# A change to a kernel

A Trainium2 kernel in raw Bass. Each change is traced through the code before it is run; then its result is given, and at the end why.

## The inputs

From the reference program:

~~~python
D_MODEL = 1024
BATCH = 1
SEQ = 256
DEPTH = 1
MLA_HEADS = 8
MLA_Q_RANK = 384
MLA_KV_RANK = 256
MLA_NOPE = 64
MLA_ROPE = 32
MLA_V = 64
MLA_SCALE = 1.0 / math.sqrt(MLA_NOPE + MLA_ROPE)
ROPE_THETA = 10000.0
FOX_HEADS = 8
FOX_DIM = 64
FOX_SCALE = 1.0 / math.sqrt(FOX_DIM)
D_FF = 2816
CONV_WIDTH = 3
BLOCK_Q = 128
EPS = 1e-6
N_ADA = 6
IN_SPLITS = (
    MLA_Q_RANK,
    MLA_KV_RANK,
    MLA_ROPE,
    FOX_HEADS * FOX_DIM,
    FOX_HEADS * FOX_DIM,
    FOX_HEADS * FOX_DIM,
    FOX_HEADS,
    D_MODEL,
    D_MODEL,
)
D_IN = sum(IN_SPLITS)
IN_OFFSETS = tuple(int(v) for v in np.cumsum(IN_SPLITS)[:-1])
D_MIX = D_MODEL
D_CONV = D_MIX // 2
D_ATTN = D_MIX - D_CONV
CONV_GROUPS = 8
HEAD_DIM = 64
V_DIM = 2 * HEAD_DIM
N_HEADS = D_ATTN // V_DIM
Q_WIDTH = N_HEADS * 2 * HEAD_DIM
D_IN_2 = 3 * D_CONV + 2 * Q_WIDTH + N_HEADS * V_DIM
Q_BLOCK = 128
N_EXPERT_GROUPS = 4
EXPERTS_PER_GROUP = 8
TOP_K = 2
D_EXPERT = D_MODEL // 2
_drawn_inputs = setup_inputs
def setup_inputs(seed=0):
    out = dict(first_inputs(seed))
    for name, value in second_inputs(seed + 1).items():
        if name != "x":
            out[name + "_2"] = value
    return out
def setup_inputs(seed=0):
    import zlib
    import numpy as np
    out = dict(_drawn_inputs(seed))
    spreads = {}
    factors = {'q_norm_g': 3.365,
     'kv_norm_g': 2.671,
     'conv_b': 3.641,
     'q_norm_g_2': 2.728,
     'k_norm_g_2': 3.502,
     'lambda_k2_2': 3.998,
     'conv_out_g_2': 11.115,
     'attn_subln_g_2': 12.358,
     'ffn_norm_g_2': 5.17}
    for name, (base, spread) in spreads.items():
        noise = np.random.default_rng([zlib.crc32(name.encode()), seed]).standard_normal(out[name].shape)
        drawn = base * np.exp(spread * noise) if base else spread * noise
        out[name] = __import__('jax').numpy.asarray(drawn.astype(out[name].dtype))
    for name, factor in factors.items():
        out[name] = (out[name] * factor).astype(out[name].dtype)
    return out
~~~

## The kernel

This version passes the check below. Parts that the changes do not touch are left out, as marked.

~~~python
import math
from contextlib import ExitStack
import numpy as np
import concourse.bass as bass
from concourse import mybir
F32 = mybir.dt.float32
F32R = mybir.dt.float32r
I32 = mybir.dt.int32
ALU = mybir.AluOpType
ACT = mybir.ActivationFunctionType
AX_X = mybir.AxisListType.X
P = 128
SEQ = 256
TT = SEQ // P
D = 1024
KD = D // P
EPS = 1e-6
NEG = -1e30
Q_RANK, KV_RANK, ROPE = 384, 256, 32
HEADS = 8
# ... lines 21 to 36 left out
UP_A = 6
TURNS = EXPERTS // PER_IT
LG = GROUPS + EXPERTS
PAIRS = EXPERTS // 2
UNIT = 8 * D_EXP
FIRST_BANKS = (3, 1, 6, 7)
UNITS = 10
PER_PAIR = 6
# ... lines 45 to 55 stand in the diff
                  ("attn_g2", 8), ("conv_w2", 12), ("conv_out_g2", 4), ("subln", 1), ("ffn_g2", 8),
                  ("qg2", 1), ("kg2", 1), ("lam", 4)):
    ROW[_name] = _at
    _at += _n
for _name, _n in (("conv_w0", 2 * FT), ("conv_w1", 2 * FT), ("conv_w2_ff", 2 * FT), ("conv_b", 2 * FT), ("c", KD),
                  ("b_forget", HEADS), ("positions", TT), ("router", KD * LG)):
    ROW[_name] = _at
    _at += _n
N_COLS = _at
XT_BASE = {1: 0, 2: KD, 4: 3 * KD}
SQ_BASE = {0: 0, 1: KD, 2: 2 * KD}
IN_BASE = {0: 0, 1: KD, 3: 2 * KD}
SH_M, SC_M, G_M, SH_F, SC_F, G_F = (i * KD for i in range(6))
# ... lines 69 to 78 stand in the diff
        item(f"ada{third}{i}", 2, 2048, [("w_ada", 2 * i, 2048 * third, 2048)], 0, None, slot)
    o = np.cumsum([0, Q_RANK, KV_RANK + ROPE, 512, 512, 520, 512, 512, 512, 512]).tolist()
# ... lines 81 to 87 stand in the diff
        ada_item(0, i)
    in_item("cq", 0)
    for i in range(2, 4):
# ... lines 91 to 109 stand in the diff
    for j in range(2):
        half_item("wo", j, "w_out", KD, 512, 2 - 2 * j)
    def up_item(j):
# ... lines 113 to 118 stand in the diff
        wide_item(f"dn{j}", "w_down", 4 * j, 4)
    for j in range(UP_A, 11):
        up_item(j)
    for j in range(3, 6):
        wide_item(f"dn{j}", "w_down", 4 * j, min(4, FT - 4 * j))
    for nm, c, acc in (("q2", 3, 0), ("k2", 4, 2), ("v2", 5, 0), ("xc", 0, 2), ("cg", 2, 0), ("bg", 1, 0)):
        item(nm, KD, 512, [("w_in_2", 0, 512 * c, 512)], 2, acc)
    wide_item("w2o_attn", "w_out_2", 4, 4)
# ... lines 127 to 129 left out
    for it in items:
        loaded[it["slot"]] += 16
        it["loaded"] = loaded[it["slot"]]
        it["before"] = last.get(it["slot"])
        last[it["slot"]] = it
        it["c0"] = n_chunk
        n_chunk += len(it["chunks"])
        it["c1"] = n_chunk
        n_ada += not it["chunks"]
        it["ada"] = n_ada
        it["at"] = at
        at += P * it["kn"] * it["n"]
    return items, n_chunk, loaded, at
# ... lines 143 to 150 left out
def build(nc, t, out):
    ctx = ExitStack()
    sems = {}
    def S(name):
        if name not in sems:
            sems[name] = ctx.enter_context(nc.semaphore(name))
        return sems[name]
    def sb(name, shape, dt=F32):
        return ctx.enter_context(nc.sbuf_tensor(name, shape, dt))
    with ctx:
        ps = ctx.enter_context(nc.psum_tensor("ps", [P, 8, 512], F32))
        ring = sb("ring", [P, RING1, SLOT])
        work = sb("work", [P, 2 * SLOT])
        early = sb("early", [P, UNIT])
        with nc.sbuf_tensor("wl", [P, CHUNKS, CHUNK], F32R) as wl:
            pass
        slot6 = sb("slot6", [P, SLOT])
        with nc.sbuf_tensor("wh", [P, CHUNKS, CHUNK], F32R) as wh:
            pass
        slot3 = sb("slot3", [P, SLOT])
# ... lines 171 to 209 left out
        bf_b = colT[:, ROW["b_forget"]:ROW["b_forget"] + HEADS]
# ... lines 211 to 216 left out
        fz = sb("fz", [P, 3, TT, HEADS])
# ... lines 218 to 223 left out
        def slot(i):
            if i < RING1:
                return ring[:, i, :]
            return {EARLY: early[:], 3: slot3[:], 4: work[:, 0:SLOT], 5: work[:, SLOT:2 * SLOT], 6: slot6[:]}[i]
# ... lines 228 to 231 left out
        CKQ = Q_RANK + KV_RANK + ROPE
        cqkv = wc[:, 0:TT * CKQ].rearrange("p (t n) -> p t n", t=TT)
# ... lines 234 to 313 left out
        items, n_chunk, base_loaded, _ = dense_items()
        IT = {it["name"]: it for it in items}
        def slot_view(it):
            return slot(it["slot"])[:, 0:it["kn"] * it["n"]].rearrange("p (k n) -> p k n", n=it["n"])
        def raw_chunk(it, ci):
            k0, kn = it["chunks"][ci]
            return slot(it["slot"])[:, k0 * it["n"]:(k0 + kn) * it["n"]], kn * it["n"]
# ... lines 321 to 327 left out
        def unit(u):
# ... lines 329 to 331 left out
            if i in UNIT_RING:
                return ring[:, IT[UNIT_RING[i]]["slot"], 0:UNIT]
            return {0: early[:], 4: slot7[:], 6: wb[:, 0:UNIT], 8: slot3[:, 0:UNIT], 9: slot6[:, 0:UNIT]}[i]
        def unit_loaded(u, passes):
            i = u % UNITS
            if i == 0:
                name = f"slot{EARLY}_loaded"
            elif i in (1, 2):
                name = f"slot{3 + i}_loaded"
            elif i in UNIT_RING:
                name = f"slot{IT[UNIT_RING[i]]['slot']}_loaded"
# ... lines 343 to 349 left out
        def _(sp):
            sp.dma_start(colT[:], W["cols"]).then_inc(S("cols_loaded"), 16)
            def load_unit(u):
                if u < PER_PASS - 1:
                    sp.dma_start(unit(u), W["experts"][u]).then_inc(unit_loaded(u, 0)[0], 16)
                else:
                    half = UNIT // 2
                    sp.dma_start(unit(u)[:, 0:half], W["experts"][u][:, 0:half]).then_inc(unit_loaded(u, 0)[0], 16)
                    sp.dma_start(unit(u)[:, half:UNIT], W["experts"][u][:, half:UNIT]).then_inc(S("quarter_loaded"), 16)
            for it in items:
                before = it["before"]
                if before and before["chunks"]:
                    sp.wait_ge(S("chunk_low"), before["c1"])
                elif before:
# ... lines 364 to 370 stand in the diff
            sp.wait_ge(S("k2_turned"), 2)
            load_unit(1)
            load_unit(2)
            sp.wait_ge(S("chunk_low"), IT["bg"]["c1"])
            load_unit(3)
            sp.wait_ge(S("chunk_used"), IT["bg"]["c1"])
            load_unit(4)
            sp.wait_ge(S("chunk_low"), IT["w2o_attn"]["c1"])
            load_unit(5)
            sp.wait_ge(S("att_logits"), 2 * HEADS + 2 * N_HEADS2)
            sp.wait_ge(S("mix_low"), N_HEADS2 + 4)
            load_unit(6)
            sp.wait_ge(S("chunk_low"), n_chunk)
            load_unit(7)
            sp.wait_ge(S("chunk_used"), n_chunk)
            load_unit(8)
            load_unit(9)
            def rest_of_pass(used):
                for u in range(UNITS, PER_PASS):
                    sp.wait_ge(S("unit_used"), used + (u - UNITS + 1))
                    load_unit(u)
            rest_of_pass(0)
            sp.wait_ge(S("npass_ready"), 1)
            n = sp.value_load(npass[0:1, 0:1], min_val=1, max_val=SEQ // CAP)
            with sp.If(n > 1):
                with sp.Fori(1, n) as p:
                    used = p * PER_PASS
                    sp.wait_ge(S("unit_used"), used)
# ... lines 399 to 401 left out
            for i in range(6):
                tt, cs = i % 2, (slice(0, 512), slice(512, 768), slice(768, 1024))[i // 2]
                sp.wait_ge(S("y_sum"), n * Y_PASS + max(i - 1, 0))
                sp.dma_start(out_v[:, tt, cs], y_tok[tt][:, cs]).then_inc(S("stored"), 16)
            sp.wait_ge(S("stored"), 96)
        @block.gpsimd
        def _(pool):
            chain = [0]
            def link(ins):
                chain[0] += 1
                ins.then_inc(S("pool_chain"), 1)
                pool.wait_ge(S("pool_chain"), chain[0])
# ... lines 414 to 451 left out
            for i in range(2):
                pool.wait_ge(S("xc_out"), i + 1)
                nc.gpsimd.tensor_tensor(cz[:, 2 * i:2 * i + 2, :], cz[:, 2 * i:2 * i + 2, :],
                                        r12_sq_b.unsqueeze(1).to_broadcast([P, 2, SEQ]), ALU.mult).then_inc(S("xc_scaled"), 1)
# ... lines 456 to 462 left out
        def _(act):
            chain = [0]
            def link(ins):
                chain[0] += 1
                ins.then_inc(S("act_chain"), 1)
                act.wait_ge(S("act_chain"), chain[0])
            def split(name, a=0, b=None):
                it = IT[name]
                for ci in range(a, len(it["chunks"]) if b is None else b):
                    c = it["c0"] + ci
                    if ci == 0:
                        act.wait_ge(S(f"slot{it['slot']}_loaded"), it["loaded"])
                    if c >= CHUNKS:
                        act.wait_ge(S("chunk_used"), c - CHUNKS + 1)
                    src, n = raw_chunk(it, ci)
                    nc.scalar.activation(wh[:, c % CHUNKS, 0:n], src, ACT.Copy).then_inc(S("chunk_high"), 1)
            def done(name):
                act.wait_ge(S("chunk_used"), IT[name]["c1"])
# ... lines 481 to 490 left out
            def norm_high(n, shift, k0=0, k1=KD):
                for k in range(k0, k1):
# ... lines 493 to 495 left out
                    else:
                        ins = nc.scalar.activation(hH[:, k, :], n_t[:, k, :], ACT.Identity, bias=shift[:, k:k + 1])
# ... lines 498 to 506 left out
            split("ckv")
            split("fq", 0, 2)
            act.wait_ge(S("lat_copied"), 4)
            for j, (c0, n) in enumerate(((0, Q_RANK), (Q_RANK, KV_RANK))):
# ... lines 511 to 516 left out
            done("fq")
            for i in range(2):
                nc.scalar.activation(fqT[:, 2 * i:2 * i + 2, :].rearrange("p a b -> p (a b)"), ps[:, IT["fq"]["acc"] + i, :],
                                     ACT.Copy, scale=FOX_SCALE).then_inc(S("fq_out"), 1)
            split("fk", 3)
            split("fv", 0, 3)
            done("fk")
            for i in range(2):
# ... lines 525 to 530 stand in the diff
                act.wait_ge(S("lat_turned"), j // 2 + 1)
# ... lines 532 to 540 stand in the diff
            def uq_out(i):
                for tt in range(TT):
                    nc.scalar.activation(q_tok[:, tt, 4 * i:4 * i + 4, :].rearrange("p h n -> p (h n)"),
                                         ps[:, IT[f"uq{i}"]["acc"] + tt, 0:384], ACT.Copy).then_inc(S("uq_out"), 1)
            def ukv_out(i):
                for tt in range(TT):
                    kv = ps[:, IT[f"ukv{i}"]["acc"] + tt, :].rearrange("p (h n) -> p h n", h=4)
                    nc.scalar.activation(k_tok[:, tt, 4 * i:4 * i + 4, 0:NOPE], kv[:, :, 0:NOPE], ACT.Copy)\
# ... lines 549 to 553 left out
            done("uq1")
# ... lines 555 to 561 left out
            def gate_out(j):
# ... lines 563 to 565 left out
                for i in range(2):
                    nc.scalar.activation(sig[:, 4 * j + 2 * i:4 * j + 2 * i + 2, :].rearrange("p a b -> p (a b)"),
                                         ps[:, IT[f"g{j}"]["acc"] + i, :], ACT.Copy).then_inc(S("gate_out"), 1)
# ... lines 569 to 574 left out
            def exps(a):
                act.wait_ge(S("att_max"), a + 1)
                for tt, (c0, n) in enumerate(((0, P), (P, 2 * P))):
                    v = prob_of(a)[:, c0:c0 + n]
                    nc.scalar.activation(v, v, ACT.Exp, bias=nmax[:, a % 4, tt:tt + 1],
# ... lines 580 to 592 left out
            for a in range(N1):
                if a in GATE_STEPS:
                    split_gate(split, GATE_STEPS.index(a) + CHUNKS - 1)
# ... lines 596 to 626 left out
            def conv_first(j):
# ... lines 628 to 630 left out
                for m in range(4):
                    tile = 2 * j + m if m < 2 else FT + 2 * j + m - 2
                    nc.scalar.activation(conv[:, j % 2, m, :], ps[:, IT[f"up{j}"]["acc"] + m // 2, 256 * (m % 2):256 * (m % 2) + 256],
                                         ACT.Identity, scale=colT[:, ROW["conv_w2_ff"] + tile:ROW["conv_w2_ff"] + tile + 1],
                                         bias=colT[:, ROW["conv_b"] + tile:ROW["conv_b"] + tile + 1]).then_inc(S("conv_1"), 1)
# ... lines 636 to 639 left out
            def ff_high(j):
                act.wait_ge(S("act_f"), j + 1)
                if j >= UP_A:
                    act.wait_ge(S("chunk_used"), IT["dn2"]["c1"])
# ... lines 644 to 684 left out
            for tt in range(TT):
                nc.scalar.activation(v2[:, tt, :], ps[:, IT["v2"]["acc"] + tt, :], ACT.Copy, scale=r12[:, tt:tt + 1])\
# ... lines 687 to 689 left out
            nc.scalar.activation(lam[:, 2:4], ps[:, 0, 0:2], ACT.Exp).then_inc(S("lam_steps"), 1)
# ... lines 691 to 697 left out
            for i in range(2):
                nc.scalar.activation(cz[:, 2 * i:2 * i + 2, :].rearrange("p a b -> p (a b)"), ps[:, IT["xc"]["acc"] + i, :],
# ... lines 700 to 798 left out
            with act.Fori(0, n) as p:
# ... lines 800 to 803 left out
                for tt in range(TT):
                    ins = nc.scalar.activation(gexp[:, tt, :], gtmp[:, tt, :], ACT.Exp, scale=rstd[:, tt:tt + 1])
                ins.then_inc(S("g_exp"), 1)
                act.wait_ge(S("e_shift"), 1)
                for tt in range(TT):
                    ins = nc.scalar.activation(ed_e[:, tt:tt + 1], ed[:, tt:tt + 1], ACT.Exp, scale=rstd[:, tt:tt + 1])
# ... lines 810 to 841 left out
                act.wait_ge(S("unit_used"), p * PER_PASS + PER_PASS)
                nc.scalar.activation(eH[:, 768:1024], ps[:, 2, 0:256], ACT.Copy).then_inc(S("e_high"), 1)
        @block.tensor
        def _(pe):
            def mm(o_, l, r, start, stop):
                return nc.tensor.matmul(o_, l, r, start=start, stop=stop, skip_group_check=True)
            def chunk(name, ci, xh, xl, by_token, banks=None, first=True, last=True, ready=None):
# ... lines 849 to 855 stand in the diff
                for kk in range(kn):
                    k = k0 + kk
                    if ready is not None:
                        pe.wait_ge(S(ready[0]), ready[1][k])
                    st, sp_ = first and k == 0, last and k == it["kn"] - 1
                    h = wh[:, c % CHUNKS, kk * n:(kk + 1) * n]
                    l = wl[:, c % CHUNKS, kk * n:(kk + 1) * n]
# ... lines 863 to 877 stand in the diff
                            o_ = ps[:, b0 + m // 2, 256 * (m % 2):256 * (m % 2) + 256]
                            mm(o_, h[:, cs], xh[:, k, :], st and m % 2 == 0, False)
                            mm(o_, h[:, cs], xl[:, k, :], False, False)
                            ins = mm(o_, l[:, cs], xh[:, k, :], False, sp_)
                ins.then_inc(S("chunk_used"), 1)
            def linear(name, xh, xl, by_token, banks=None, first=True, last=True, ready=None):
                for ci in range(len(IT[name]["chunks"])):
                    chunk(name, ci, xh, xl, by_token, banks, first, last, ready)
            def ada_part(third, i):
                it = IT[f"ada{third}{i}"]
                pe.wait_ge(S(f"slot{it['slot']}_loaded"), it["loaded"])
# ... lines 889 to 894 left out
                ins.then_inc(S("ada_used"), 1)
# ... lines 896 to 909 left out
            def norm_spread(ready, count, src, bank, c0=0):
                pe.wait_ge(S(ready), count)
                for tt in range(TT):
                    ins = mm(ps[:, bank, c0 + tt * P:c0 + tt * P + P], src[:, tt:tt + 1].to_broadcast([P, P]), ident[:],
# ... lines 914 to 922 left out
            for i in range(2, 4):
                ada_part(0, i)
            ada_turn(0)
            linear("cq", hH, hL, True, ready=("norm_in", [IN_BASE[0] + k + 1 for k in range(KD)]))
            linear("ckv", hH, hL, True)
            pe.wait_ge(S("lat_copied"), 2)
            linear("fq", hH, hL, False)
# ... lines 930 to 941 stand in the diff
                    ins = nc.tensor.transpose(ps[:, 4 + j // 2, 256 * (j % 2) + P * tt:256 * (j % 2) + P * tt + P], src, ident[:])
                if j % 2 or j == 4:
                    ins.then_inc(S("lat_turned"), 1)
            ada_part(1, 2)
            pe.wait_ge(S("fk_out"), 2)
            linear("uq0", aH, aL, True, ready=("lat_low", [1, 2, 3]))
            pe.wait_ge(S("logf_steps"), 3)
            logf = fz[:, 2]
            mm(ps[:, 6, 256:264], tri, logf[:, 0, :], False, True)
            mm(ps[:, 6, 264:272], ones, logf[:, 0, :], False, False)
            mm(ps[:, 6, 264:272], tri, logf[:, 1, :], False, True).then_inc(S("f_cum"), 1)
            pe.wait_ge(S("lat_low"), 5)
            for r in (0, 64):
                mm(ps[r:r + 8, 5, 0:256], logf[:, 0, :], tri_ones[:], True, False)
            for r in (0, 64):
                ins = mm(ps[r:r + 8, 5, 128:256], logf[:, 1, :], tri, False, True)
            ins.then_inc(S("f_cum"), 1)
            pe.wait_ge(S("fv_out"), 2)
            linear("uq1", aH, aL, True)
            pe.wait_ge(S("uq_out"), 2)
            linear("ukv0", aH[:, 3:5], aL[:, 3:5], True)
            ada_part(1, 3)
# ... lines 964 to 983 left out
            def fox_scores(a):
                if a >= 2:
                    pe.wait_ge(S("att_in"), a)
                for tt, (c0, n) in enumerate(((0, P), (P, 2 * P))):
# ... lines 988 to 990 left out
                    for i in range(2):
                        r = slice(64 * i, 64 * i + HEADS)
                        ins = mm(ps[:, 2 + i, c0:c0 + n], ident[r, 64 * i + a + i:64 * i + a + i + 1].to_broadcast([HEADS, P]),
# ... lines 994 to 1060 left out
            it = IT["wo1"]
            c = it["c0"] + 3
            pe.wait_ge(S("chunk_low"), c + 1)
            for m in range(4):
                o_ = ps[:, it["acc"] + m // 2, 256 * (m % 2):256 * (m % 2) + 256]
                for kk in range(2):
                    h = wh[:, c % CHUNKS, kk * it["n"] + m * P:kk * it["n"] + m * P + P]
                    l = wl[:, c % CHUNKS, kk * it["n"] + m * P:kk * it["n"] + m * P + P]
                    mm(o_, h, hH[:, 6 + kk, :], False, False)
                    mm(o_, h, hL[:, 6 + kk, :], False, False)
                    ins = mm(o_, l, hH[:, 6 + kk, :], False, kk == 1)
# ... lines 1072 to 1092 left out
            it = IT["dn5"]
            pe.wait_ge(S("chunk_low"), it["c1"])
            for m in range(KD):
                o_ = ps[:, 4 + m // 2, 256 * (m % 2):256 * (m % 2) + 256]
                for kk in range(2):
                    h = wh[:, (it["c0"] + kk) % CHUNKS, m * P:m * P + P]
                    l = wl[:, (it["c0"] + kk) % CHUNKS, m * P:m * P + P]
                    mm(o_, h, aH[:, 8 + kk, :], False, False)
                    mm(o_, h, aL[:, 8 + kk, :], False, False)
                    ins = mm(o_, l, aH[:, 8 + kk, :], False, kk == 1)
# ... lines 1103 to 1202 left out
            it = IT["w2o_attn"]
            c = it["c0"]
            pe.wait_ge(S("chunk_low"), c + 1)
            pe.wait_ge(S("mix_low"), 1)
            for m in (4, 5, 6, 7, 0, 1, 2, 3):
# ... lines 1208 to 1210 left out
                o_ = ps[:, m // 2, 256 * (m % 2):256 * (m % 2) + 256]
                mm(o_, wh[:, c % CHUNKS, cs], aH[:, 4, :], m % 2 == 0, False)
                mm(o_, wh[:, c % CHUNKS, cs], aL[:, 4, :], False, False)
                ins = mm(o_, wl[:, c % CHUNKS, cs], aH[:, 4, :], False, False)
# ... lines 1215 to 1229 left out
            for m in range(4):
                for tt in range(TT):
                    for g in range(2):
                        c0 = 8 * tt + 2 * m + g
                        ins = mm(ps[64 * g:64 * g + 64, 6 + m // 2, 256 * (m % 2) + P * tt:256 * (m % 2) + P * tt + P],
                                 rstd[:, c0:c0 + 1].to_broadcast([P, 64]), ident[:], tt == 0 and m % 2 == 0, True)
# ... lines 1236 to 1249 left out
            it = IT["w2o_conv"]
            c = it["c0"] + 3
            pe.wait_ge(S("chunk_low"), c + 1)
            pe.wait_ge(S("mix_low"), 8)
            for m in range(KD):
                cs = slice(m * P, m * P + P)
                o_ = ps[:, m // 2, 256 * (m % 2):256 * (m % 2) + 256]
                mm(o_, wh[:, c % CHUNKS, cs], aH[:, 3, :], False, False)
                mm(o_, wh[:, c % CHUNKS, cs], aL[:, 3, :], False, False)
                ins = mm(o_, wl[:, c % CHUNKS, cs], aH[:, 3, :], False, True)
# ... lines 1260 to 1281 left out
            def gather(parity, i, bank):
                pick = pick_in[parity]
                for kk in range(2):
                    k = 2 * i + kk
                    o_ = ps[:, bank, 256 * kk:256 * kk + 256]
                    for tt in range(TT):
                        mm(o_, hnH[:, tt, k * P:k * P + P], pick[:, tt, :], kk == 0 and tt == 0, False)
                        ins = mm(o_, hnL[:, tt, k * P:k * P + P], pick[:, tt, :], False, tt == TT - 1)
# ... lines 1290 to 1401 left out
        def _(dve):
            chain = [0]
            V = nc.vector
            def link(ins):
                chain[0] += 1
                ins.then_inc(S("dve_chain"), 1)
                dve.wait_ge(S("dve_chain"), chain[0])
            def split(name, a=0, b=None):
                it = IT[name]
                for ci in range(a, len(it["chunks"]) if b is None else b):
                    c = it["c0"] + ci
                    dve.wait_ge(S("chunk_high"), c + 1)
                    src, n = raw_chunk(it, ci)
                    V.tensor_tensor(wl[:, c % CHUNKS, 0:n], src, wh[:, c % CHUNKS, 0:n].bitcast(F32), ALU.subtract)\
                        .then_inc(S("chunk_low"), 1)
            def done(name):
                dve.wait_ge(S("chunk_used"), IT[name]["c1"])
            def mean_sq(dst, src, width, sem):
                V.tensor_scalar(dst, src, 1.0 / width, EPS, ALU.mult, ALU.add).then_inc(S(sem), 1)
# ... lines 1421 to 1426 left out
            def norm_apply(n, bc, scale, shift, between=None):
                def low(k):
                    dve.wait_ge(S("norm_high"), IN_BASE[n] + k + 1)
                    if shift is None:
                        ins = V.tensor_tensor(hL[:, k, :], n_t[:, k, :], hH[:, k, :].bitcast(F32), ALU.subtract)
                    else:
                        ins = V.scalar_tensor_tensor(out=hL[:, k, :], in0=n_t[:, k, :], scalar=shift[:, k:k + 1],
                                                     in1=hH[:, k, :].bitcast(F32), op0=ALU.add, op1=ALU.subtract)
# ... lines 1435 to 1458 left out
            link(V.tensor_scalar(trig[:, 1], trig[:, 1], magic, None, ALU.add))
            link(V.tensor_scalar(trig[:, 1], trig[:, 1], magic, None, ALU.subtract))
            cur = trig[:, 0]
            for part in two_pi_parts():
                link(V.scalar_tensor_tensor(out=trig[:, 2], in0=trig[:, 1], scalar=-part, in1=cur, op0=ALU.mult, op1=ALU.add))
# ... lines 1464 to 1469 left out
            V.tensor_tensor(wr, wr, colT[:, ROW["ffn_g2"]:ROW["ffn_g2"] + KD].unsqueeze(2).to_broadcast([P, KD, LG]),
# ... lines 1471 to 1476 left out
            V.tensor_scalar(trig[:, 4], trig[:, 1], -2.0, 1.0, ALU.mult, ALU.add).then_inc(S("rope_steps"), 1)
            sin_t, cos_t = trig[:, 3], trig[:, 4]
            def ada_row_out(third):
                dve.wait_ge(S("ada_used"), 4 * third + 4)
                V.tensor_copy(ada_rows[third], ps[:, 7, :]).then_inc(S("ada_row"), 1)
            def ada_out(third):
# ... lines 1483 to 1486 left out
                link(V.tensor_tensor(dst, src, b, ALU.add))
# ... lines 1488 to 1490 left out
            V.scalar_tensor_tensor(out=scale_m[:], in0=adaT[:, SC_M:SC_M + KD], scalar=1.0,
                                   in1=colT[:, ROW["mix_g"]:ROW["mix_g"] + KD], op0=ALU.add, op1=ALU.mult)\
# ... lines 1493 to 1495 left out
            dve.wait_ge(S("x_loaded"), 16)
            norm_apply(0, ps[:, 4, 0:SEQ], scale_m, adaT[:, SH_M:SH_M + KD])
            split("ckv")
            done("cq")
            for tt in range(TT):
                V.tensor_copy(cqkv[:, tt, 0:Q_RANK], ps[:, IT["cq"]["acc"] + tt, 0:Q_RANK]).then_inc(S("lat_copied"), 1)
            split("fq", 0, 2)
# ... lines 1503 to 1508 stand in the diff
            mean_sq(ms[:, 2:4], ssq[:, 2:4], KV_RANK, "lat_ms")
            split("fk", 0, 3)
            dve.wait_ge(S("lat_rstd"), 1)
            for j, (c0, n) in enumerate(((0, Q_RANK), (Q_RANK, KV_RANK))):
                for tt in range(TT):
                    v = cqkv[:, tt, c0:c0 + n]
                    ins = V.tensor_scalar(v, v, rstd[:, 2 * j + tt:2 * j + tt + 1], None, ALU.mult)
# ... lines 1516 to 1528 stand in the diff
                dve.wait_ge(S("lat_high"), min(2 * (j // 2) + 2, 5))
# ... lines 1530 to 1543 stand in the diff
            ada_row_out(1)
            ada_out(1)
            V.tensor_copy(lam[:, 4:5], adaT[:, 0:1]).then_inc(S("ada_cols"), 1)
            split("g0", 2)
            def rope(x1, x2, cos_b, sin_b, tmp_a, tmp_b, last_sem):
                V.tensor_tensor(tmp_a, x2, sin_b, ALU.mult)
                link(V.tensor_tensor(tmp_b, x1, sin_b, ALU.mult))
                V.tensor_tensor(x1, x1, cos_b, ALU.mult)
                link(V.tensor_tensor(x2, x2, cos_b, ALU.mult))
                V.tensor_tensor(x1, x1, tmp_a, ALU.subtract)
                ins = V.tensor_tensor(x2, x2, tmp_b, ALU.add)
# ... lines 1555 to 1559 left out
            r0 = Q_RANK + KV_RANK
# ... lines 1561 to 1563 left out
            for tt in range(TT):
                V.tensor_copy(k_tok[:, tt, :, NOPE:QK], cqkv[:, tt, r0:r0 + ROPE].unsqueeze(1).to_broadcast([P, HEADS, ROPE]))
# ... lines 1566 to 1568 left out
            cos_b = cos_t.unsqueeze(2).to_broadcast([P, TT, HEADS, HALF])
            sin_b = sin_t.unsqueeze(2).to_broadcast([P, TT, HEADS, HALF])
# ... lines 1571 to 1576 left out
            def logits_in(a):
# ... lines 1578 to 1586 left out
                if a < HEADS:
                    for tt, (c0, n) in enumerate(((0, P), (P, 2 * P))):
                        ins = V.scalar_tensor_tensor(out=p[:, c0:c0 + n], in0=src[:, c0:c0 + n],
                                                     scalar=f_tok[:, tt, a:a + 1], in1=mask[:, c0:c0 + n],
                                                     op0=ALU.add, op1=ALU.add)
                elif a < 2 * HEADS:
                    ins = V.scalar_tensor_tensor(out=p, in0=src, scalar=MLA_SCALE, in1=mask[:],
                                                 op0=ALU.mult, op1=ALU.add)
                else:
                    ins = V.tensor_tensor(p, src, mask[:], ALU.add)
# ... lines 1597 to 1607 left out
            def o_low(j):
                dve.wait_ge(S("o_high"), j + 1)
                V.tensor_tensor(aL[:, (j + 4) % 8, :], ps[:, 5 + j % 2, 0:SEQ], aH[:, (j + 4) % 8, :].bitcast(F32),
                                ALU.subtract).then_inc(S("o_low"), 1)
# ... lines 1612 to 1615 left out
            for a in range(N1):
# ... lines 1617 to 1619 left out
                if a in GATE_STEPS:
                    split_gate(split, GATE_STEPS.index(a) + CHUNKS - 1)
# ... lines 1622 to 1627 left out
            def o_proj(name, i):
                done(f"{name}{i}")
                for j in range(2):
                    m = 4 * i + 2 * j
                    dve.wait_ge(S("sig_ready"), i + 1 + (2 if name == "of" else 0))
                    src = ps[:, IT[f"{name}{i}"]["acc"] + j, :].rearrange("p (a b) -> p a b", a=2)
                    if name == "om":
                        V.tensor_tensor(yF[:, m:m + 2, :], sig[:, m:m + 2, :], src, ALU.mult).then_inc(S("om_out"), 1)
                    else:
                        link(V.tensor_tensor(sig[:, 8 + m:10 + m, :], sig[:, 8 + m:10 + m, :], src, ALU.mult))
                        V.tensor_tensor(yF[:, m:m + 2, :], yF[:, m:m + 2, :], sig[:, 8 + m:10 + m, :], ALU.add)\
# ... lines 1639 to 1642 left out
            V.scalar_tensor_tensor(out=scale_f[:], in0=adaT[:, SC_F:SC_F + KD], scalar=1.0,
                                   in1=colT[:, ROW["ffn_g"]:ROW["ffn_g"] + KD], op0=ALU.add, op1=ALU.mult)\
# ... lines 1645 to 1648 left out
            for i in range(2):
# ... lines 1650 to 1652 left out
                V.tensor_tensor(hL[:, 4 * i:4 * i + 4, :], yF[:, 4 * i:4 * i + 4, :], hH[:, 4 * i:4 * i + 4, :].bitcast(F32),
                                ALU.subtract).then_inc(S("y_low"), 1)
            split("wo1", 0, 3)
            def residual(m, src, scale, sem):
                V.scalar_tensor_tensor(out=xT[:, m, :], in0=src, scalar=scale, in1=xT[:, m, :], op0=ALU.mult, op1=ALU.add)\
                    .then_inc(S(sem), 1)
            for i in range(2):
                if i == 0:
                    done("wo0")
                for j in range(4):
# ... lines 1663 to 1666 left out
                    residual(4 * i + j, ps[:, IT[f"wo{i}"]["acc"] + j // 2, 256 * (j % 2):256 * (j % 2) + 256],
# ... lines 1668 to 1675 left out
            def conv_rest(j):
                dve.wait_ge(S("conv_1"), 4 * j + 4)
                for tap, row in ((1, "conv_w1"), (2, "conv_w0")):
                    for m in range(4):
                        tile = 2 * j + m if m < 2 else FT + 2 * j + m - 2
                        src = ps[:, IT[f"up{j}"]["acc"] + m // 2, 256 * (m % 2):256 * (m % 2) + 256 - tap]
                        v = conv[:, j % 2, m, tap:SEQ]
                        ins = V.scalar_tensor_tensor(out=v, in0=src, scalar=colT[:, ROW[row] + tile:ROW[row] + tile + 1], in1=v,
                                                     op0=ALU.mult, op1=ALU.add)
# ... lines 1685 to 1692 left out
            def ff_low(j):
                dve.wait_ge(S("ff_high"), j + 1)
                k = 2 * j if j < UP_A else 2 * (j - UP_A)
                V.tensor_tensor(aL[:, k:k + 2, :], actF[:, j % 2], aH[:, k:k + 2, :].bitcast(F32), ALU.subtract)\
# ... lines 1697 to 1718 left out
            def low_2(k):
                dve.wait_ge(S("norm_high"), IN_BASE[3] + k + 1)
                V.scalar_tensor_tensor(out=hL[:, k, :], in0=xT[:, k, :], scalar=scale_2[:, k:k + 1],
                                       in1=hH[:, k, :].bitcast(F32), op0=ALU.mult, op1=ALU.subtract).then_inc(S("norm_in"), 1)
# ... lines 1723 to 1746 left out
            def tok_out(name, dst):
                done(name)
                for tt in range(TT):
                    V.tensor_copy(dst[:, tt, :], ps[:, IT[name]["acc"] + tt, :]).then_inc(S(f"{name}_out"), 1)
# ... lines 1751 to 1760 left out
            def mean_sq_of(dst, src, n, width, sem):
                for tt in range(TT):
                    ins = V.tensor_scalar(dst[:, n * tt:n * tt + n], src[:, n * tt:n * tt + n], 1.0 / width, eps_r[:, tt:tt + 1],
                                          ALU.mult, ALU.add)
                ins.then_inc(S(sem), 1)
            def tok_sum(name, width, n):
                dve.wait_ge(S(f"{name}_sq"), 1)
                link(V.tensor_reduce(ms[:, 0:n], sq2.rearrange("p t (h n) -> p (t h) n", n=width), AX_X, ALU.add))
                mean_sq_of(ms, ms, n // TT, width, f"{name}_ms")
            def tok_norm(name, src, dst, width, n, sem):
                dve.wait_ge(S(f"{name}_rstd"), 1)
                V.tensor_tensor(dst.rearrange("p t (h n) -> p (t h) n", n=width), src.rearrange("p t (h n) -> p (t h) n", n=width),
                                rstd[:, 0:n].unsqueeze(2).to_broadcast([P, n, width]), ALU.mult).then_inc(S(sem), 1)
# ... lines 1774 to 1779 left out
            def low_o2(h):
                dve.wait_ge(S("mix_high"), h + 1)
                V.scalar_tensor_tensor(out=aL[:, 4 + h, :], in0=ps[:, 5 - h % 2, 0:SEQ], scalar=sub8[:, 0:1],
                                       in1=aH[:, 4 + h, :].bitcast(F32), op0=ALU.mult, op1=ALU.subtract)\
# ... lines 1784 to 1799 left out
            link(V.tensor_tensor(lam[:, 5:6], lam[:, 3:4], lam[:, 2:3], ALU.subtract))
            link(V.tensor_scalar(lam[:, 5:6], lam[:, 5:6], LAM_INIT, None, ALU.subtract))
            def diff_p(h):
                a0, a1 = N1 + 2 * h, N1 + 2 * h + 1
                b0, b1 = a0 % 4, a1 % 4
                dve.wait_ge(S("att_exp"), 2 * a1 + 2)
                V.reciprocal(rinv_o[:, h, :], rsum[:, b0, :])
                link(V.reciprocal(rinv[:, b1, :], rsum[:, b1, :]))
                link(V.scalar_tensor_tensor(out=rinv[:, b1, :], in0=rinv[:, b1, :], scalar=lam[:, 5:6], in1=rsum[:, b0, :],
                                            op0=ALU.mult, op1=ALU.mult))
                for tt, (c0, n) in enumerate(((0, P), (P, 2 * P))):
                    v = prob_of(a0)[:, c0:c0 + n]
                    ins = V.scalar_tensor_tensor(out=v, in0=prob_of(a1)[:, c0:c0 + n], scalar=rinv[:, b1, tt:tt + 1], in1=v,
                                                 op0=ALU.mult, op1=ALU.add)
                ins.then_inc(S("diff_p"), 1)
            def taps(tap):
                for m in range(4):
# ... lines 1817 to 1819 left out
                    ins = V.scalar_tensor_tensor(out=v, in0=cz[:, m, 0:SEQ - tap], scalar=colT[:, col:col + 1], in1=v,
                                                 op0=ALU.mult, op1=ALU.add)
# ... lines 1822 to 1838 left out
            for i in range(2):
                V.tensor_tensor(cz[:, 2 * i:2 * i + 2, :],
                                ps[:, IT["cg"]["acc"] + i, :].rearrange("p (a b) -> p a b", a=2),
# ... lines 1842 to 1863 left out
            for i in range(2):
                v = cy[:, 2 * i:2 * i + 2, :]
                V.tensor_tensor(v, v, ps[:, IT["bg"]["acc"] + i, :].rearrange("p (a b) -> p a b", a=2), ALU.mult)\
# ... lines 1867 to 1882 left out
            for m in range(4):
                dve.wait_ge(S("mix_high"), N_HEADS2 + m + 1)
                V.tensor_tensor(aL[:, m, :], cy[:, m, :], aH[:, m, :].bitcast(F32), ALU.subtract).then_inc(S("mix_low"), 1)
            split("w2o_conv", 2)
            V.tensor_copy(eL[:, 640:640 + 2 * P], tri_ones[:]).then_inc(S("mixF"), 1)
            for m in range(KD):
# ... lines 1889 to 1892 left out
                V.tensor_tensor(xT[:, m, :], ps[:, m // 2, 256 * (m % 2):256 * (m % 2) + 256], xT[:, m, :], ALU.add)\
# ... lines 1894 to 1896 left out
            def low_tokens(i):
# ... lines 1898 to 1901 left out
                V.tensor_tensor(hnL[:, tt, cs], y_tok[tt][:, cs], hnH[:, tt, cs].bitcast(F32), ALU.subtract)\
                    .then_inc(S("hn_low"), 1)
            gl = lg[:, :, 0:GROUPS]
            def wide(v, n):
                return v.unsqueeze(2).to_broadcast([P, TT, n])
# ... lines 1907 to 1909 left out
            link(V.tensor_tensor(gtmp, gtmp, desc[:, 0:GROUPS].unsqueeze(1).to_broadcast([P, TT, GROUPS]), ALU.mult))
            link(V.tensor_reduce(wm, gtmp, AX_X, ALU.max))
            link(V.tensor_tensor(goh, gtmp, wide(wm, GROUPS), ALU.is_equal))
            gw = goh.unsqueeze(3).to_broadcast([P, TT, GROUPS, EPG])
            link(V.tensor_tensor(gprod, lg[:, :, GROUPS:LG].rearrange("p t (g e) -> p t g e", g=GROUPS), gw, ALU.mult))
            link(V.tensor_reduce(lsel, gprod.rearrange("p t g e -> p t e g"), AX_X, ALU.add))
            link(V.tensor_tensor(beats, lsel.unsqueeze(2).to_broadcast([P, TT, EPG, EPG]),
                                 lsel.unsqueeze(3).to_broadcast([P, TT, EPG, EPG]), ALU.is_gt))
            link(V.tensor_tensor(beats, beats, later[:].unsqueeze(1).to_broadcast([P, TT, EPG, EPG]), ALU.mult))
            V.tensor_reduce(lost, beats, AX_X, ALU.add)
            link(V.tensor_reduce(kept, beats.rearrange("p t a b -> p t b a"), AX_X, ALU.add))
            link(V.scalar_tensor_tensor(out=lost, in0=lost, scalar=float(EPG - 2), in1=kept, op0=ALU.add, op1=ALU.subtract))
            desc_b = desc[:].unsqueeze(1).to_broadcast([P, TT, EPG])
            link(V.tensor_tensor(etmp, lost, desc_b, ALU.is_lt))
            V.tensor_tensor(sel, etmp.unsqueeze(2).to_broadcast([P, TT, GROUPS, EPG]), gw, ALU.mult).then_inc(S("sel"), 1)
            V.tensor_tensor(gtmp, gl, wide(gmax, GROUPS), ALU.subtract).then_inc(S("g_shift"), 1)
# ... lines 1926 to 1933 left out
            link(V.tensor_scalar(npass[0:1, 1:2], npass_f[0:1, 0:1], float(CAP - 1), None, ALU.add))
            V.tensor_scalar(npass[0:1, 0:1], npass[0:1, 1:2], int(math.log2(CAP)), None, ALU.arith_shift_right)\
                .then_inc(S("npass_ready"), 1)
            def pick_tokens(e0, parity):
                for tt in range(TT):
                    V.tensor_tensor(pick_in[parity][:, tt, :].rearrange("p (e s) -> p e s", e=PER_IT),
                                    slot_no[:].unsqueeze(1).to_broadcast([P, PER_IT, CAP]),
                                    posm[:, tt, e0:e0 + PER_IT].unsqueeze(2).to_broadcast([P, PER_IT, CAP]), ALU.is_equal)\
# ... lines 1942 to 1947 left out
            V.scalar_tensor_tensor(out=oh1, in0=lost, scalar=2.0, in1=desc_b, op0=ALU.add, op1=ALU.is_equal)
            link(V.scalar_tensor_tensor(out=oh2, in0=lost, scalar=1.0, in1=desc_b, op0=ALU.add, op1=ALU.is_equal))
            V.tensor_reduce(m1, lsel, AX_X, ALU.max)
            link(V.tensor_tensor(l2, oh2, lsel, ALU.mult))
            link(V.tensor_reduce(m2, l2, AX_X, ALU.add))
            V.tensor_tensor(ed, m2, m1, ALU.subtract).then_inc(S("e_shift"), 1)
            dve.wait_ge(S("norm_rstd"), 5)
            for tt in range(TT):
                V.tensor_copy(comb[:, tt, :, 2], rstd[:, tt:tt + 1].to_broadcast([P, PAIRS]))
            dve.wait_ge(S("g_exp"), 1)
            link(V.tensor_reduce(gsum, gexp, AX_X, ALU.add))
# ... lines 1959 to 1961 left out
            link(V.tensor_scalar(w1, ed_e, 1.0, None, ALU.add))
# ... lines 1963 to 1966 left out
            link(V.tensor_tensor(oh1, oh1, oh2, ALU.add))
            link(V.tensor_tensor(oh1, oh1, wide(ggate, EPG), ALU.mult))
            for tt in range(TT):
                ins = V.tensor_tensor(comb[:, tt].rearrange("p (g a) c -> p g a c", g=GROUPS)[:, :, :, 0:2],
                                      oh1[:, tt].rearrange("p (a c) -> p a c", c=2).unsqueeze(1)
                                      .to_broadcast([P, GROUPS, EPG // 2, 2]),
                                      goh[:, tt].unsqueeze(2).unsqueeze(3).to_broadcast([P, GROUPS, EPG // 2, 2]), ALU.mult)
# ... lines 1974 to 1977 left out
            with dve.Fori(0, n) as p:
                def add_put(at, tt, c0, n, bank):
# ... lines 1980 to 1982 left out
                    V.tensor_tensor(v, v, ps[:, bank, 0:n], ALU.add).then_inc(S("y_sum"), 1)
                def low_out(at, c0, n, bank):
                    dve.wait_ge(S("e_high"), p * E_PASS + (at + 1))
                    cs = slice(c0, c0 + n)
                    V.tensor_tensor(eL[:, cs], ps[:, bank, 0:n], eH[:, cs].bitcast(F32), ALU.subtract).then_inc(S("e_low"), 1)
# ... lines 1988 to 2012 left out
                V.tensor_scalar(slot_no[:], slot_no[:], float(CAP), None, ALU.add).then_inc(S("slot_next"), 1)
                dve.wait_ge(S("slot_next"), p + 1)
                pick_tokens(0, 0)
def kernel(**inputs):
# ... lines 2017 to 2019 left out
    given = {k: np.asarray(v) for k, v in inputs.items()}
# ... lines 2021 to 2035 left out
    items, _, _, total = dense_items()
    dense = np.empty(total, np.float32)
    for it in items:
# ... lines 2039 to 2051 left out
    t = {name: nc.dram_tensor(name, a.shape, mybir.dt.from_np(a.dtype), kind="ExternalInput").ap() for name, a in feeds.items()}
# ... lines 2053 to 2057 left out
~~~

## The check

Each version is built for the chip and then run in the instruction-level simulator with its race detector on. The run must end, and the outputs must be finite and agree with the reference within bounds. A version can fail by a data race, a semaphore race, a deadlock, NaN or inf, wrong values, a read of memory that it has not written, or a refusal by the build. The simulator fills memory that was never written with NaN and refuses most reads of bytes that still belong to an earlier tile.

## Change 1, to the kernel above

~~~diff
--- before.py
+++ after.py
@@ -45,11 +45,11 @@
 PER_PASS = PER_PAIR * PAIRS
 Y_PASS = 4 * PAIRS + 2
 E_PASS = 2 * PAIRS + 1
-SLOT = 8 * 520
+SLOT = 8 * 512
+RING1 = 3
+CHUNK = 2 * 512
+CHUNKS = 4
 EARLY = 7
-RING1 = 3
-CHUNK = 2 * 520
-CHUNKS = 4
 ROW = {}
 _at = 0
 for _name, _n in (("b_ada", 48), ("mix_g", 8), ("q_g", 3), ("kv_g", 2), ("ffn_g", 8), ("fin_g", 8),
@@ -69,10 +69,11 @@
 def dense_items():
     items = []
     ring = [0]
+    turns = [0, 1, 2, EARLY]
     def item(name, kn, n, srcs, per_chunk, acc=None, slot=None):
         chunks = [(k, min(per_chunk, kn - k)) for k in range(0, kn, per_chunk)] if per_chunk else []
         if slot is None:
-            slot = ring[0] % RING1
+            slot = turns[ring[0] % len(turns)]
             ring[0] += 1
         items.append({"name": name, "kn": kn, "n": n, "srcs": srcs, "chunks": chunks, "acc": acc, "slot": slot})
     def ada_item(third, i, slot=None):
@@ -81,7 +82,10 @@
     win = {nm: (o[i], o[i + 1] - o[i]) for i, nm in enumerate(["cq", "ckv", "fq", "fk", "fv", "g0", "g1", "g2", "g3"])}
     def in_item(nm, acc):
         c0, n = win[nm]
-        item(nm, KD, n, [("w_in", 0, c0, n)], 2, acc)
+        if nm == "ckv":
+            item(nm, KD, n + HEADS, [("w_in", 0, c0, n), ("w_in", 0, win["fv"][0] + 512, HEADS)], 2, acc)
+        else:
+            item(nm, KD, min(n, 512), [("w_in", 0, c0, min(n, 512))], 2, acc)
     def half_item(nm, i, w, kn, n, acc):
         item(f"{nm}{i}", kn, n, [(w, 0, n * i, n)], 2, acc)
     for i in range(2):
@@ -91,19 +95,19 @@
         ada_item(0, i, 2 + i)
     in_item("ckv", 2)
     in_item("fq", 0)
-    ada_item(1, 0, EARLY)
+    ada_item(1, 0)
     in_item("fk", 2)
-    ada_item(1, 1, EARLY)
+    ada_item(1, 1)
     in_item("fv", 0)
-    ada_item(1, 2, EARLY)
+    ada_item(1, 2)
     half_item("uq", 0, "w_uq", 3, 384, 2)
     half_item("uq", 1, "w_uq", 3, 384, 0)
     half_item("ukv", 0, "w_ukv", 2, 512, 2)
-    ada_item(1, 3, EARLY)
+    ada_item(1, 3)
     half_item("ukv", 1, "w_ukv", 2, 512, 0)
     for i, acc in enumerate((2, 0, 0, 0)):
         in_item(f"g{i}", acc)
-        ada_item(2, i, EARLY)
+        ada_item(2, i)
     for nm, w in (("om", "w_o_mla"), ("of", "w_o_fox")):
         for j in range(2):
             half_item(nm, j, w, 4, 512, 2 - 2 * j)
@@ -113,6 +117,8 @@
         item(f"up{j}", KD, 512, [("w_up", 0, 256 * j, 256), ("w_up", 0, D_FF + 256 * j, 256)], 2, 2 - 2 * (j % 2))
     def wide_item(nm, w, k0, kn):
         item(nm, kn, D, [(w, k0, 0, D)], 1)
+    turns.remove(EARLY)
+    ring[0] = 0
     for j in range(UP_A):
         up_item(j)
     for j in range(3):
@@ -364,7 +370,7 @@
                     sp.wait_ge(S("ada_used"), before["ada"])
                 n = it["kn"] * it["n"]
                 if it["name"] == "up4":
-                    sp.wait_ge(S("ada_used"), IT["ada23"]["ada"])
+                    sp.wait_ge(S("chunk_low"), max(a["c1"] for a in items if a["slot"] == EARLY))
                     load_unit(0)
                 sp.dma_start(slot(it["slot"])[:, 0:n], W["dense"][it["at"]:it["at"] + P * n].rearrange("(p n) -> p n", p=P))\
                     .then_inc(S(f"slot{it['slot']}_loaded"), 16)
@@ -525,6 +531,9 @@
                 nc.scalar.activation(fkT[:, 2 * i:2 * i + 2, :].rearrange("p a b -> p (a b)"), ps[:, IT["fk"]["acc"] + i, :],
                                      ACT.Copy).then_inc(S("fk_out"), 1)
             split("fv", 3)
+            act.wait_ge(S("logf_steps"), 1)
+            link(nc.scalar.activation(fz[:, 1], fz[:, 1], ACT.Exp))
+            nc.scalar.activation(fz[:, 1], fz[:, 1], ACT.Ln, bias=1.0).then_inc(S("logf_steps"), 1)
             split("uq0")
             split("uq1", 0, 1)
             for j in range(5):
@@ -532,9 +541,6 @@
                 g = colT[:, ROW["q_g"] + j:ROW["q_g"] + j + 1]
                 nc.scalar.activation(aH[:, j, :], ps[:, 4 + j // 2, 256 * (j % 2):256 * (j % 2) + 256], ACT.Copy, scale=g)\
                     .then_inc(S("lat_high"), 1)
-            act.wait_ge(S("logf_steps"), 1)
-            link(nc.scalar.activation(fz[:, 1], fz[:, 1], ACT.Exp))
-            nc.scalar.activation(fz[:, 1], fz[:, 1], ACT.Ln, bias=1.0).then_inc(S("logf_steps"), 1)
             split("uq1", 1)
             split("ukv0")
             done("uq0")
@@ -849,7 +855,6 @@
                 it = IT[name]
                 n = it["n"]
                 b0 = it["acc"] if banks is None else banks
-                main = n if n > 520 else min(n, 512)
                 k0, kn = it["chunks"][ci]
                 c = it["c0"] + ci
                 pe.wait_ge(S("chunk_low"), c + 1)
@@ -863,15 +868,10 @@
                     if by_token:
                         for tt in range(TT):
                             ts = slice(tt * P, tt * P + P)
-                            o_ = ps[:, b0 + tt, 0:main]
-                            mm(o_, xh[:, k, ts], h[:, 0:main], st, False)
-                            mm(o_, xl[:, k, ts], h[:, 0:main], False, False)
-                            ins = mm(o_, xh[:, k, ts], l[:, 0:main], False, sp_)
-                            if n > main:
-                                o_ = ps[:, 4, tt * (n - main):(tt + 1) * (n - main)]
-                                mm(o_, xh[:, k, ts], h[:, main:n], st and tt == 0, False)
-                                mm(o_, xl[:, k, ts], h[:, main:n], False, False)
-                                ins = mm(o_, xh[:, k, ts], l[:, main:n], False, sp_)
+                            o_ = ps[:, b0 + tt, 0:n]
+                            mm(o_, xh[:, k, ts], h, st, False)
+                            mm(o_, xl[:, k, ts], h, False, False)
+                            ins = mm(o_, xh[:, k, ts], l, False, sp_)
                     else:
                         for m in range(n // P):
                             cs = slice(m * P, m * P + P)
@@ -930,12 +930,12 @@
             pe.wait_ge(S("ada_row"), 1)
             ada_part(1, 0)
             pe.wait_ge(S("lat_copied"), 4)
+            pe.wait_ge(S("fz_in"), 1)
             linear("fk", hH, hL, False)
             ada_part(1, 1)
             pe.wait_ge(S("fq_out"), 2)
             linear("fv", hH, hL, True)
             pe.wait_ge(S("lat_n"), 1)
-            pe.wait_ge(S("fz_in"), 1)
             for j in range(5):
                 for tt in range(TT):
                     src = cqkv[:, tt, j * P:j * P + P]
@@ -1503,6 +1503,12 @@
             done("ckv")
             for tt in range(TT):
                 V.tensor_copy(cqkv[:, tt, Q_RANK:CKQ], ps[:, IT["ckv"]["acc"] + tt, 0:CKQ - Q_RANK]).then_inc(S("lat_copied"), 1)
+            c0 = CKQ - Q_RANK
+            link(V.tensor_tensor(fz[:, 0], ps[:, IT["ckv"]["acc"]:IT["ckv"]["acc"] + TT, c0:c0 + HEADS],
+                                 bf_b.unsqueeze(1).to_broadcast([P, TT, HEADS]), ALU.add))
+            V.scalar_tensor_tensor(out=fz[:, 1], in0=fz[:, 0], scalar=-1.0, in1=fz[:, 0], op0=ALU.mult, op1=ALU.min)\
+                .then_inc(S("logf_steps"), 1)
+            V.tensor_scalar(fz[:, 0], fz[:, 0], 0.0, None, ALU.min).then_inc(S("fz_in"), 1)
             split("fq", 2)
             dve.wait_ge(S("lat_sq"), 4)
             link(V.tensor_scalar(ms[:, 0:2], ssq[:, 0:2], 1.0 / Q_RANK, EPS, ALU.mult, ALU.add))
@@ -1516,13 +1522,10 @@
             ins.then_inc(S("lat_n"), 1)
             split("fk", 3)
             split("fv")
+            dve.wait_ge(S("logf_steps"), 2)
+            V.tensor_tensor(fz[:, 2], fz[:, 0], fz[:, 1], ALU.subtract).then_inc(S("logf_steps"), 1)
             split("uq0")
             done("fv")
-            link(V.tensor_tensor(fz[:, 0], ps[:, 4, 0:TT * HEADS].rearrange("p (t h) -> p t h", t=TT),
-                                 bf_b.unsqueeze(1).to_broadcast([P, TT, HEADS]), ALU.add))
-            V.scalar_tensor_tensor(out=fz[:, 1], in0=fz[:, 0], scalar=-1.0, in1=fz[:, 0], op0=ALU.mult, op1=ALU.min)\
-                .then_inc(S("logf_steps"), 1)
-            V.tensor_scalar(fz[:, 0], fz[:, 0], 0.0, None, ALU.min).then_inc(S("fz_in"), 1)
             for tt in range(TT):
                 V.tensor_copy(fv_tok[:, tt, :], ps[:, IT["fv"]["acc"] + tt, :]).then_inc(S("fv_out"), 1)
             for j in range(5):
@@ -1530,14 +1533,12 @@
                 g = colT[:, ROW["q_g"] + j:ROW["q_g"] + j + 1]
                 V.scalar_tensor_tensor(out=aL[:, j, :], in0=ps[:, 4 + j // 2, 256 * (j % 2):256 * (j % 2) + 256], scalar=g,
                                        in1=aH[:, j, :].bitcast(F32), op0=ALU.mult, op1=ALU.subtract).then_inc(S("lat_low"), 1)
-            dve.wait_ge(S("logf_steps"), 2)
-            V.tensor_tensor(fz[:, 2], fz[:, 0], fz[:, 1], ALU.subtract).then_inc(S("logf_steps"), 1)
+            split("uq1")
             dve.wait_ge(S("f_cum"), 2)
             V.tensor_copy(f_tok[:].rearrange("p t h -> p (t h)"), ps[:, 6, 256:256 + TT * HEADS]).then_inc(S("f_out"), 1)
             for r in (0, 64):
                 ins = V.tensor_scalar(nFT[r:r + HEADS, :], ps[r:r + HEADS, 5, 0:256], -1.0, None, ALU.mult)
             ins.then_inc(S("f_out"), 1)
-            split("uq1")
             split("ukv0")
             split("ukv1")
             split("g0", 0, 2)
~~~

### Trace

1. Hunks in diff order.
   - Constants: `SLOT` 4160→4096, `CHUNK` 1040→1024. The sizes of `work`, `slot3`, `slot6`, `wl`, `wh` and the ring change.
   - `turns = [0, 1, 2, EARLY]`: slot rotation, with `slot7_loaded`.
   - `in_item`: ckv gets 8 forget columns (n = 288+8 = 296); fv becomes 512 wide.
   - Third-1 and third-2 ada items lose their fixed `EARLY` slot.
   - `turns.remove(EARLY)`, `ring[0] = 0` before the up items.
   - SP: unit 0's load waits on `chunk_low` instead of `ada_used`.
   - ACT: the Exp and Ln on `fz[:, 1]` move ahead of `split("uq0")`.
   - PE `chunk`: the bank 4 side output goes; `fz_in` is now waited for before fk.
   - DVE: the fz block moves after ckv, with source banks 2 and 3, columns 288:296.
   - DVE: `fz[:, 2]` with `logf_steps` moves before `split("uq0")`; `split("uq1")` moves before the `f_cum` wait.

2. Do the sizes fit? The widest items: 8·512 = 4096 (fq, fk, fv, g, up, wo, q2, k2, v2, xc, cg, bg), 4·1024 = 4096 (wide), 2·2048 = 4096 (ada). All equal `SLOT`. `early` holds UNIT = 8·D_EXP; D_EXPERT is 512, giving 4096. Chunks are 2·512, 2·296 = 592 or 1·1024, all within 1024. `wl` is 4·1024 = 4096, the size of the `slot6` overlay. The layout of `wc`, `wb` and `slot7` is left out, so nothing is claimed about them.

3. Slots by hand: ada00 0, ada01 1, cq 2, ada02 4, ada03 5, ckv 7, fq 0, ada10 1, fk 2, ada11 7, fv 0, ada12 1, uq0 2, uq1 7, ukv0 0, ada13 1, ukv1 2, g0 7, ada20 0, g1 1, ada21 2, g2 7, ada22 0, g3 1, ada23 2, om0 7, om1 0, of0 1, of1 2, wo0 7, wo1 0. After the reset up0 takes 0. The old ring had 21 entries before up0, and 21 % 3 = 0, so later slots are unchanged. `loaded` and `before` are recomputed from the list, so semaphore targets follow.

4. Can SP, issuing in list order, deadlock? uq1 waits for ada11 to be used; PE runs `ada_part(1, 1)` before fv, ahead of anything that needs uq1. ukv0 waits for fv's lows, ada13 for ada12, g1 for ada13 (PE runs it straight after ukv0). ada22 now waits for ada20, weaker than the old ada21-on-ada20 chain. of1 now waits for ada23's use; PE's place for `ada_part(2, 3)` is left out. No cycle shows in the printed lines.

5. Is unit 0's load safe? The largest `c1` among slot 7 items is wo0's. `chunk_low` at that value means DVE has read all of wo0, and each low follows its `chunk_high`, so ACT has read it too. ada11 was released before uq1 was loaded over it. Closed by `sp.wait_ge(S("chunk_low"), max(...))`.

6. Are the forget columns right? `("w_in", 0, win["fv"][0] + 512, HEADS)` takes the last 8 of fv's 520 columns. They land at 288:296 of banks 2 and 3, and `c0 = CKQ - Q_RANK` = 672−384 = 288. The read `ps[:, 2:4, 288:296]` is [P,2,8], one PSUM input beside SBUF `bf_b`: legal on VectorE. `done("ckv")` stands before it. In `chunk`, n = 296 starts and stops each bank as one group.

7. Could fk (acc 2) overwrite banks 2 and 3 too soon? PE waits `lat_copied` 4 and `fz_in` 1. `fz_in` follows the linked PSUM read. Meanwhile PE runs fq in banks 0 and 1 and ada in bank 7, so banks 2 and 3 are not shared. Closed.

8. `fz[:, 2]` reads `fz[:, 0]`, written by an unlinked `tensor_scalar` on the same engine. The Trainium skill's Vector engine page says program order does not make such a read safe. Is there a semaphore path? Chunk indices: cq 0–3, ckv 4–7, fq 8–11, fk 12–15, fv 16–19. ACT's split of chunk 16 waits `chunk_used` 13, fk's first chunk, which PE issues after `fz_in`. DVE's `split("fv")` waits `chunk_high` 17. So `fz[:, 0]` is complete by then. `fz[:, 1]` is covered by `logf_steps` 2, from ACT's Ln.

9. Does the moved chain deadlock? ACT runs `split("fv", 3)` before waiting `logf_steps` 1, which DVE gave just after ckv. DVE's `split("fv")` needs only ACT's fv chunks; then `logf_steps` 2 arrives from ACT. PE's fv gets all its lows. uq1's second chunk (23) needs `chunk_used` 20, fv's end, and ACT reaches it after the five `lat_high`. No loop.

10. What else did the old place of `logf_steps` 3 order? Before the change, DVE issued it after all five lat_low instructions. PE does:
    `linear("uq0", aH, aL, True, ready=("lat_low", [1, 2, 3]))`, then `pe.wait_ge(S("logf_steps"), 3)`, then `mm(ps[:, 6, 256:264], tri, ...)` and two more into bank 6, and only then `pe.wait_ge(S("lat_low"), 5)`.
    The latents for j = 4 are in `ps[:, 4 + j // 2, ...]` = bank 6, columns 0:256. ACT reads them for `lat_high` 5 and DVE for `lat_low` 5.

11. Is there now a wait between those reads and PE's bank 6 writes? `logf_steps` 3 is given before `split("uq0")`, thus before any lat_low. uq0's lows also come before lat_low. uq0's strictest wait is k = 2, `lat_low` 3, which covers j = 0, 1, 2. j = 3 and j = 4 are not covered; DVE's j = 4 only waits `lat_high` 5 and holds nothing back on PE. `fk_out` 2 is given by ACT before its lat_high loop, so it does not cover ACT's j = 4 read either; DVE's third low needs `lat_high` 4, still not 5. So both the ACT and the DVE read of bank 6 are unordered with PE's matmuls.

12. Do disjoint columns excuse it? The Trainium skill's PSUM page says a TensorE write and a VectorE or ScalarE access to one bank and quadrant collide even at disjoint columns, and that guarding is by bank × quadrant. All 128 partitions are touched here. The kernel itself keeps to banks: DVE's `lat_high` wait, `min(2 * (j // 2) + 2, 5)`, delays j = 0 until ACT has left the whole bank. The `lat_low` 5 wait covers only the later bank 5 writes.

13. Would timing hide it? Between `lat_low` 3 and the first bank 6 matmul PE has six 384-column matmuls; DVE has two 256-column operations. DVE may well finish first in time, in which case the values stay right, since 256:272 and 0:256 are disjoint. A detector that works from ordering would still report it; one that only looks at overlap might not.

14. Remaining places. The transposes into banks 4–6 lost their `fz_in` wait, but PE met it before fk, and bank 4 no longer holds forget columns. The `f_cum` 2 wait still precedes both f_out reads. These hold.

15. Weighing: slots, shapes, forget columns and the fz chain hold on the printed lines. The one fault is the lost order between the j = 4 latent reads and PE's `ps[:, 6, 256:264]` writes, a bank 6 conflict. The forecast is a data race on that bank; the doubt is whether it is judged by order or by time.

Verdict before the run: it fails with a data race (chance of passing: 33 in 100).

### Result

The version failed with a data race.

~~~text
PsumBankConflict: PSUM bank conflict (core 0): PE WRITE(ps) and the earlier DVE READ(ps) both use PSUM bank 6, partitions 0-31, and nothing orders them: the earlier instruction is DVE instruction #87 and engine PE is only synchronized with DVE instructions through #85.
Prior Instruction I-8789 : DVE TensorScalarPtr wait:S[lat_high]>=5 out=[dt.float32r@aL_set+1024:[[3072, 128], [1, 256]]] in=[dt.float32@ps_set+3072:[[4096, 128], [1, 256]], dt.float32@colT_set+60:[[598, 128], [1, 1]], dt.float32@aH_set+1024:[[3072, 128], [1, 256]]] op0=AluOpType.mult reverse0=False op1=AluOpType.subtract reverse1=False apply_transpose=False is_tensor_scalar_addr=False is_scalar_tensor_tensor=True is_tensor_tensor_scan=False negate_second_output=False  update:S[lat_low]++1
Current Instruction I-2882 :  PE Matmult wait:S[logf_steps]>=3 out=[dt.float32@ps_set+3328:[[4096, 128], [1, 8]]] in=[dt.float32@fz_set+32:[[48, 128], [1, 8]], dt.float32@tri_ones_set:[[256, 128], [1, 128]]] start_tensor_calc=False stop_tensor_calc=True tile_size=(128, 128) tile_position=(0, 0) 
~~~

## Trying a fix

Step 11 found it. DVE #87 is the fifth `lat_low` read at `ps_set+3072`; the PE write at `ps_set+3328` is in the same bank 6, synchronized only through #85. The existing `lat_low` 5 wait must precede all three bank 6 matmuls; it covers ACT's read through `lat_high` 5.

~~~diff
--- before.py
+++ after.py
@@ -947,9 +947,9 @@
             linear("uq0", aH, aL, True, ready=("lat_low", [1, 2, 3]))
             pe.wait_ge(S("logf_steps"), 3)
+            pe.wait_ge(S("lat_low"), 5)
             logf = fz[:, 2]
             mm(ps[:, 6, 256:264], tri, logf[:, 0, :], False, True)
             mm(ps[:, 6, 264:272], ones, logf[:, 0, :], False, False)
             mm(ps[:, 6, 264:272], tri, logf[:, 1, :], False, True).then_inc(S("f_cum"), 1)
-            pe.wait_ge(S("lat_low"), 5)
             for r in (0, 64):
                 mm(ps[r:r + 8, 5, 0:256], logf[:, 0, :], tri_ones[:], True, False)
~~~

After `lat_low` 5, both engines have left banks 4 to 6, so the bank 6 and bank 5 matmuls are ordered. No cycle arises: the five lows need `lat_high` and the already issued transposes, while DVE waits for `f_cum` only after them. Counts and space stay unchanged. The remaining risk is in left-out lines, likely the placing of `ada_part(2, i)` against the new slot rotation, or a later fault hidden by this one. Chance of passing: 85 in 100.

The patched version passed the check.

The run confirms that the DVE #87 and PE bank 6 conflict is gone and that the moved wait builds and ends; it does not single out the ACT read, and the patched version was not run on a chip. The patch cures the fault. The three bank 6 matmuls come after the fifth low again, as they did before the change, and the rest of the change is kept.

## Why change 1 failed

The deciding rule is from the Trainium skill's PSUM page: two engines collide on one bank × quadrant even at disjoint columns. The check applied the same bank rule. In the kernel before the change, `logf_steps` 3 came after the fifth low on DVE, so PE's wait for it also covered both bank 6 reads. A chip can be harmed too, with `PSUM_COLLISION` and mostly wrong data for the reader, if the accesses overlap in time; not run.

The trace in hindsight. The forecast was right, and by the real cause. Steps 10 and 11 decided it, and they hold.

Step 2 is false in "Chunks are 2·512, 2·296 = 592 or 1·1024": cq and uq have chunks of 2·384 = 768, which also fit in 1024.

Step 13's doubt, order or overlap, is settled: the message speaks of what "nothing orders". The ACT read named in step 11 is not in the message; it has the same gap, and the patched version closes it through `lat_high` 5. Step 2 left the layout of `wc`, `wb` and `slot7` open, and step 4 the place of `ada_part(2, 3)`, as left-out lines; the patched version passed with them as they are.

To carry over. When a semaphore increment is moved earlier on its engine, list the reads and writes that used to stand before it. For each one that conflicts with what the waiting engine does next, check that some chain of waits still orders the two; for two engines in PSUM, judge the conflict by bank and quadrant, not by column.
